# A change to a kernel

A Trainium2 kernel in raw Bass for eight cores. Each change is traced through the code before it is run; then its result is given, and at the end why.

## The inputs

From the reference program:

~~~python
D_MODEL = 1024
BATCH = 8
SEQ = 2048
DEPTH = 1
DEC_BATCH = 128
DEC_SEQ = 8
PAST_LEN = 16384
MIX_W = D_MODEL
LRU_W = MIX_W // 2
LRU_HEADS = 8
LRU_HD = LRU_W // LRU_HEADS
LRU_C = 8.0
CONV_W = 4
POOL_W = MIX_W - LRU_W
POOL_WINDOWS = (2, 4, 8, 16)
POOL_GROUPS = len(POOL_WINDOWS)
POOL_GW = POOL_W // POOL_GROUPS
POOL_BUF = max(POOL_WINDOWS) - 1
D_FF = ((8 * D_MODEL // 3 + 127) // 128) * 128
FFN_CONV_W = 3
EPS = 1e-6
def setup_inputs(seed: int = 0) -> dict:
    key = jax.random.key(seed)
    ks = iter(jax.random.split(key, 40))
    f32 = jnp.float32
    def nrm(shape, s):
        return jax.random.normal(next(ks), shape, f32) * s
    L = DEPTH
    a0 = jax.random.uniform(next(ks), (L, LRU_W), f32, 0.9, 0.999)
    s = a0 ** (1.0 / LRU_C)
    lam = jnp.log(s) - jnp.log1p(-s)
    return {
        "x_prompt": nrm((BATCH, SEQ, D_MODEL), 1.0),
        "x_sample": nrm((DEC_BATCH, DEC_SEQ, D_MODEL), 1.0),
        "c_prompt": nrm((BATCH, D_MODEL), 1.0),
        "c_sample": nrm((DEC_BATCH, D_MODEL), 1.0),
        "state_conv": nrm((L, DEC_BATCH, CONV_W - 1, LRU_W), 1.0),
        "state_lru": nrm((L, DEC_BATCH, LRU_W), 0.5),
        "state_pool": nrm((L, DEC_BATCH, POOL_BUF, POOL_W), 1.0),
        "state_ffn_conv": nrm((L, DEC_BATCH, FFN_CONV_W - 1, 2 * D_FF), 1.0),
        "w_ada": nrm((L, D_MODEL, 6 * D_MODEL), D_MODEL ** -0.5),
        "b_ada": nrm((L, 6 * D_MODEL), 0.01),
        "g_pre1": 1.0 + nrm((L, D_MODEL), 0.1),
        "w_in": nrm((L, D_MODEL, 2 * LRU_W + POOL_W), D_MODEL ** -0.5),
        "w_conv": nrm((L, CONV_W, LRU_W), CONV_W ** -0.5),
        "b_conv": nrm((L, LRU_W), 0.01),
        "w_a": nrm((L, LRU_HEADS, LRU_HD, LRU_HD), LRU_HD ** -0.5),
        "b_a": nrm((L, LRU_W), 0.01),
        "w_i": nrm((L, LRU_HEADS, LRU_HD, LRU_HD), LRU_HD ** -0.5),
        "b_i": nrm((L, LRU_W), 0.01),
        "lam": lam,
        "w_pool": nrm((L, POOL_GROUPS, POOL_GW, POOL_GW), POOL_GW ** -0.5),
        "pool_scale": 1.0 + nrm((L, POOL_W), 0.1),
        "w_out": nrm((L, LRU_W + POOL_W, D_MODEL), (LRU_W + POOL_W) ** -0.5),
        "g_post1": 1.0 + nrm((L, D_MODEL), 0.1),
        "g_pre2": 1.0 + nrm((L, D_MODEL), 0.1),
        "w_up": nrm((L, D_MODEL, 2 * D_FF), D_MODEL ** -0.5),
        "w_fconv": nrm((L, FFN_CONV_W, 2 * D_FF), FFN_CONV_W ** -0.5),
        "b_fconv": nrm((L, 2 * D_FF), 0.01),
        "w_down": nrm((L, D_FF, D_MODEL), D_FF ** -0.5),
        "g_post2": 1.0 + nrm((L, D_MODEL), 0.1),
    }
~~~

## The kernel

This version passes the check below. Parts that the changes do not touch are left out, as marked.

~~~python
import numpy as np
from contextlib import ExitStack
import concourse.bass as bass
import concourse.mybir as mybir
from concourse.bass_utils import run_bass_kernel_spmd
F32 = mybir.dt.float32
BF16 = mybir.dt.bfloat16
AF = mybir.ActivationFunctionType
ALU = mybir.AluOpType
NCORES = 8
D = 1024
SEQ = 2048
DFF = 2816
NJ = 22
TM = 512
NPT = SEQ // TM
NT = NPT + 1
# ... lines 18 to 21 left out
HS = 2 + SEQ
HB = HS + 160
HC = HB + 17
# ... lines 25 to 28 left out
V_CONV, V_GATE, V_PSC, V_FFN, V_BADA, V_INVC, NV = 0, 24, 40, 44, 220, 236, 296
SC, SL, SP_, PC, PL, PP, NSM = 0, 192, 256, 1216, 1228, 1232, 1292
# ... lines 31 to 43 left out
        self.sem = sem
        self.n = 0
    def inc(self, ins):
        ins.then_inc(self.sem, 1)
        self.n += 1
        return self.n
def nsub(k):
    return 1 if k == NPT else 4
def has(k, i=0):
    return 0 <= k < NT and i < nsub(k)
def turns(k):
    both = [(1, k + 1, 0), (1, k + 1, 1), (2, k - 1, 0), (2, k - 1, 1), (1, k + 1, 2), (1, k + 1, 3), (2, k - 1, 2), (2, k - 1, 3)]
    return [(n, t, i) for n, t, i in both if has(t, i)]
TURN = {key: n + 1 for n, key in enumerate(key for k in range(-1, NT + 1) for key in turns(k))}
def build_nc():
# ... lines 59 to 85 left out
    with ExitStack() as st:
        def at(name, off, shape, dt=F32):
            return nc.alloc_sbuf_tensor_at("sb_" + name, list(shape), dt, offset=BASE + off)
        def sem(name):
            return st.enter_context(nc.semaphore(name))
        vecs = at("vecs", 0, [128, NV])
        dvec = at("dvec", 1184, [128, 32])
# ... lines 93 to 96 left out
        stM = at("stM", 2080, [128, NSM])
# ... lines 98 to 100 left out
        w_out_sb = at("w_out_sb", 68160, [128, 8, 1024], BF16)
        wg_sb = at("wg_sb", 84544, [128, 8, 128], BF16)
        wpool_sb = at("wpool_sb", 86592, [128, 4, 128], BF16)
        SC1 = at("SC1", 87616, [128, 1024])
# ... lines 105 to 112 stand in the diff
        junk = at("junk", 137600, [128, 1024], BF16)
        hT = at("hT", 140864, [128, 8, TM], BF16)
        thr = at("thr", 149056, [128, 4, TM])
        thi = at("thi", 157248, [128, 4, TM])
# ... lines 117 to 124 stand in the diff
        stage = at("stage", 7936, [128, 2, 8, 1024], BF16)
        bada = at("bada", 40960, [12, 512])
        silu = at("silu", 2080, [128, 8, 17], BF16)
# ... lines 128 to 145 left out
        ps = st.enter_context(nc.psum_tensor("ps", [128, 8, 512], F32))
        d_vecs, d_cst, d_bada, d_sel, d_stm, d_stf = [sem("d_" + n) for n in ("vecs", "cst", "bada", "sel", "stm", "stf")]
        d_gb = [sem("d_gb%d" % i) for i in range(2)]
        d_ada = [sem("d_ada%d" % i) for i in range(2)]
        d_win = [sem("d_win%d" % i) for i in range(2)]
        d_wg, d_wpool, d_wout = sem("d_wg"), sem("d_wpool"), sem("d_wout")
        d_xn = [sem("d_xn%d" % i) for i in range(2)]
        d_x0 = [sem("d_x0%d" % i) for i in range(2)]
        d_xr = [sem("d_xr%d" % i) for i in range(2)]
        d_x1 = [sem("d_x1%d" % i) for i in range(2)]
        d_ms = [sem("d_ms%d" % i) for i in range(2)]
        d_mS1, d_mG, d_mS2 = sem("d_mS1"), sem("d_mG"), sem("d_mS2")
        d_wu = [sem("d_wu%d" % i) for i in range(4)]
        d_wdA, d_wdB, d_G2, d_so = sem("d_wdA"), sem("d_wdB"), sem("d_G2"), sem("d_so")
        d_xl = [sem("d_xl%d" % i) for i in range(4)]
        d_y = [sem("d_y%d" % i) for i in range(4)]
        d_ylast = sem("d_ylast")
        p_ada, p_bin, p_be, p_bc, p_T, p_P, p_X, p_B, p_Gt, p_Z, p_W, p_U, p_D = [
# ... lines 164 to 173 stand in the diff
            o = V_FFN + (h * NJ + j) * 4 + k
            return vecs[:, o:o + 1]
        def hb_gate(gate, q):
            return dvec[:, gate * 4 + q: gate * 4 + q + 1]
        def hcl(q):
            return dvec[:, 12 + q: 13 + q]
# ... lines 180 to 182 left out
        vg3 = vecs[:, V_GATE:V_GATE + 16].rearrange("p (q k) -> p q k", k=4)
        dv4 = dvec[:, 0:16].rearrange("p (k q) -> p k q", q=4)
        def seqs(k):
            return (128, 16, 8) if k == NPT else (TM, 1, TM)
        def v3(ap2d, k):
            return ap2d.rearrange("p (s w) -> p s w", s=seqs(k)[1])
# ... lines 189 to 197 stand in the diff
            return xs if k == NPT else xp[k * TM + i * 128: k * TM + (i + 1) * 128, :]
        def bank2(lo):
            return ps[:, lo:lo + 2, :].rearrange("p a b -> p (a b)")
        def x_rows(k, i):
            if k == 0 and i >= 2:
                return x0b[:, i - 2, :], d_x0[i - 2], 16
            return xn[:, i % 2, :], d_xn[i % 2], 16 * (2 * k + i // 2 if k else 1)
# ... lines 205 to 211 stand in the diff
        def ada_bank(pi):
            return {1: 7, 2: 4, 3: 6}.get(pi, 0)
        def wide_bank(pi):
            return {2: 2, 3: 6}.get(pi, 0)
        def last_turn(k):
            return max(TURN[key] for kk in range(-1, k + 1) for key in turns(kk))
        def u_ji(n):
            j, r = divmod(n, NT)
# ... lines 220 to 243 left out
        def pe_prog(pe):
            need = Need(pe)
            def ada(pi):
# ... lines 247 to 266 left out
                for half in range(2):
                    pe.matmul(ps[0:17, lo + half, :], lhsT=sel[:, 2 * PARTS[pi] + half, :], rhs=bada[:, :], start=True, stop=False)
                    for k in range(8):
                        ins = pe.matmul(ps[0:17, lo + half, :], lhsT=silu[:, k, :], rhs=stage[:, pi % 2, k, half * 512:(half + 1) * 512],
                                        start=False, stop=(k == 7))
                ins.then_inc(p_ada, 1)
            def shift_in(b):
# ... lines 274 to 277 left out
                for c in ((0, 1, 2, 3, 4, 5, 6, 7), (8, 9, 10, 11))[b]:
                    for k in range(8):
                        ins = pe.matmul(ps[:, (6, 0)[b], (c % 8) * 17:(c % 8 + 1) * 17], lhsT=w_in_sb[:, c, k, :], rhs=shT[:, k, :], start=(k == 0), stop=(k == 7))
                ins.then_inc(p_bin, 1)
            def bcast(pi):
                lo = wide_bank(pi)
                need(v_oh, 1)
                need(v_ada, pi + 1)
                for half in range(2):
                    ins = pe.matmul(ps[:, lo + half, :], lhsT=onerow[:, :], rhs=rt[0:17, ROWS[pi] % 2, half * 512:(half + 1) * 512], start=True, stop=True)
                ins.then_inc(p_bc, 1)
            def P(k, g):
                N = seqs(k)[0]
                need(d_win[1], 16)
                need(a_gg, 4 * k + 3 + g // 2)
                for kk in range(8):
                    ins = pe.matmul(ps[:, 2 + g, 0:N], lhsT=w_in_sb[:, 8 + g, kk, :], rhs=hT[:, kk, 0:N], start=(kk == 0), stop=(kk == 7))
                ins.then_inc(p_P, 1)
            def Q(k, q):
                N = seqs(k)[0]
                need(d_win[0], 16)
                if q < 2:
# ... lines 300 to 306 stand in the diff
                for half, sg in ((0, p_X), (1, p_B)):
                    for kk in range(8):
                        ins = pe.matmul(ps[:, 2 + 2 * (q % 2) + half, 0:N], lhsT=w_in_sb[:, 4 * half + q, kk, :], rhs=hT[:, kk, 0:N],
                                        start=(kk == 0), stop=(kk == 7))
                    ins.then_inc(sg, 1)
            def gates(k, q):
                N = seqs(k)[0]
                need(d_wg, 16)
                pe.wait_ge(g_xcb, 4 * k + q + 1)
                need(v_bin, 1)
                need(a_th, 4 * k + q)
# ... lines 318 to 336 stand in the diff
                need(a_Z, 4 * k + 4)
                need(v_mix, 4 * k + 4)
# ... lines 339 to 351 stand in the diff
                kind, k, i = key
                n = TURN[key]
                need(a_id, 1)
                if kind == 1:
                    pe.wait_ge(v_n1, sub(k, i) + 1)
                else:
                    pe.wait_ge(v_n2, sub(k, i) + 1)
                need(a_T, n - 2)
                if k == 1 and kind == 1:
                    need(v_bin, 2)
                if k == 0 and kind == 1:
                    need(a_bc, 1)
                elif key == (2, NPT, 0):
                    need(v_c, 2)
                else:
                    it = k - 1 if kind == 1 else k + 1
                    if it >= 1:
                        need(v_rw, sub(it - 1, 0) + 1)
                tb = turn_bank(n)
                slot = 2 * (kind - 1) + i % 2
                for c in range(8):
                    ins = pe.transpose(out=tb[:, c * 128:(c + 1) * 128], in_=hb[:, slot, c * 128:(c + 1) * 128], identity=identb[:])
                ins.then_inc(p_T, 1)
# ... lines 375 to 381 stand in the diff
                        ins = pe.matmul(ps[:, 4 + h, 0:17], lhsT=wu[:, 0, kk, h, :], rhs=h2T[:, kk, HB:HC], start=(kk == 0), stop=(kk == 7))
                ins.then_inc(p_be, 1)
            def U(n):
                j, i = u_ji(n)
                c0, N = u_cols(i)
                need(d_wu[j % 4], 16 * (j // 4 + 1))
                need(g_ms, 1)
                need(a_T, TURN[2, i, 3] if i < NPT else len(TURN))
# ... lines 390 to 396 stand in the diff
                if n == 3:
                    need(v_rw, NS)
                for h in range(2):
                    need(v_c, 2 * (n - 4) + h + 1)
                    if is_mixed(n - 4):
                        need(v_hs, u_ji(n - 4)[0] + 1)
                    for kk in range(8):
                        ins = pe.matmul(ps[:, 2 * (n % 4) + h, 0:N], lhsT=wu[:, j % 4, kk, h, :], rhs=h2T[:, kk, c0:c0 + N], start=(kk == 0), stop=(kk == 7))
                    ins.then_inc(p_U, 1)
            def Dn(i):
# ... lines 407 to 412 left out
                if i == NS - 1:
                    for half in range(2):
                        for j in range(NJ):
                            wd = wdA[:, j, :] if j < NWA else wdB[:, j - NWA, :]
                            ins = pe.matmul(ps[:, r + half, :], lhsT=fT[:, j, i * 128:(i + 1) * 128], rhs=wd[:, half * 512:(half + 1) * 512],
# ... lines 418 to 420 left out
                for j in range(NJ):
# ... lines 422 to 424 left out
                    for half in range(2):
                        ins = pe.matmul(ps[:, r + half, :], lhsT=fT[:, j, i * 128:(i + 1) * 128], rhs=wd[:, half * 512:(half + 1) * 512],
# ... lines 427 to 432 left out
            for k in range(NT + 1):
                if k < NT:
# ... lines 435 to 449 left out
                    P(k, 2)
                    P(k, 3)
                    if k == 0:
# ... lines 453 to 470 stand in the diff
                    bcast(3)
                    ada(4)
            shift_up()
            for n in range(4):
                U(n)
            T((2, NPT, 0))
# ... lines 477 to 480 left out
        def act_prog(act):
            need = Need(act)
            ch = Step(a_ch)
# ... lines 484 to 488 left out
            def norm1(k, i0):
                if not has(k, i0):
                    return
                n = min(2, nsub(k) - i0)
                for i in range(i0, i0 + n):
                    rows, done, cnt = x_rows(k, i)
                    need(a_ch, ch.n)
                    act.wait_ge(done, cnt)
                    c = ch.inc(act.activation(out=junk[:], in_=rows, func=AF.Square, accum_out=stat(S_N1, sub(k, i))))
                rstd(S_N1, sub(k, i0), n, c, a_r1)
            def sqW(k, i):
                if not has(k, i):
                    return
                s = sub(k, i)
                act.wait_ge(p_W, s + 1)
                need(a_ch, ch.n)
                c = ch.inc(act.activation(out=junk[:], in_=bank2(w_bank(k, i)), func=AF.Square, accum_out=stat(S_W, s)))
                rstd(S_W, s, 1, c, a_rW)
            def norm2(k, i):
                if not has(k, i):
                    return
                s = sub(k, i)
                act.wait_ge(v_x1, s + 1)
                need(a_ch, ch.n)
                c = ch.inc(act.activation(out=junk[:], in_=xr[:, i % 2, :], func=AF.Square, accum_out=stat(S_N2, s)))
                rstd(S_N2, s, 1, c, a_r2)
            def evT(key):
# ... lines 516 to 520 left out
                src = turn_bank(n).rearrange("p (c t) -> p c t", c=8)
                if kind == 1:
                    need(p_P, 4 * k)
                    act.copy(out=hT[:, :, i * 128:(i + 1) * 128], in_=src).then_inc(a_T, 1)
                elif k < NPT:
                    need(p_ada, 6)
                    c0 = 2 + k * TM + i * 128
                    act.copy(out=h2T[:, :, c0:c0 + 128], in_=src).then_inc(a_T, 1)
                else:
                    need(g_ms, 1)
                    dst = h2T[:, :, HS:HB].rearrange("p c (s w) -> p c s w", w=10)
                    for c in range(8):
                        ins = act.copy(out=dst[:, c, :, 2:10], in_=src[:, c, :].rearrange("p (s w) -> p s w", w=8))
                    ins.then_inc(a_T, 1)
            def spread(pi, dst):
                act.wait_ge(p_bc, WIDE[pi] + 1)
                act.copy(out=dst[:], in_=bank2(wide_bank(pi))).then_inc(a_bc, 1)
# ... lines 538 to 552 stand in the diff
                need(v_xc, 4 * k + q - 1)
                need(g_tc, 4 * k + q - 1)
                b = 2 + 2 * (q % 2)
                if k < NPT:
                    need(v_bin, 1)
                    act.activation(out=extc[:, q % 2, 3:3 + TM], in_=ps[:, b, :], func=AF.Identity, bias=bF[:, q, 0:1])
                else:
                    act.wait_ge(v_sb, 2 * q + 1)
# ... lines 561 to 563 left out
                act.activation(out=xc[:, q, 0:N], in_=ps[:, b, 0:N], func=AF.Identity, scale=v_conv(q, 3),
                               bias=dvec[:, 24 + q:25 + q] if k < NPT else v_conv(q, 4)).then_inc(a_xc, 1)
                act.wait_ge(p_B, 4 * k + q + 1)
                if k == NPT:
                    act.wait_ge(v_sb, 2 * q + 2)
                act.activation(out=gg[:, q, 0:N], in_=ps[:, b + 1, 0:N], func=AF.Gelu_apprx_tanh,
                               bias=bF[:, 4 + q, 0:1] if k < NPT else 0.0).then_inc(a_gg, 1)
            def tanh(k, q):
                N = seqs(k)[0]
# ... lines 573 to 576 left out
                act.activation(out=thi[:, q, 0:N], in_=ps[:, 7, 0:N], func=AF.Tanh, scale=0.5, bias=hb_gate(1, q)).then_inc(a_th, 1)
            def decay(k, q):
                if not has(k):
                    return
                N = seqs(k)[0]
                act.wait_ge(a_th, 4 * k + q + 1)
                act.activation(out=thr[:, q, 0:N], in_=thr[:, q, 0:N], func=AF.Exp, scale=hcl(q), bias=hcl(q)).then_inc(a_a, 1)
            def mult(k, p):
                if not has(k):
                    return
                N = seqs(k)[0]
                act.wait_ge(g_a2, 4 * k + 2 * p + 2)
                m = mbuf[:, 2 * p:2 * p + 2, 0:N]
                c = ch.inc(act.activation(out=m, in_=m, func=AF.Ln, scale=-1.0, bias=1.0))
                act.wait_ge(a_ch, c)
                act.activation(out=m, in_=m, func=AF.Exp, scale=0.5, bias=LOGHALF).then_inc(a_em, 1)
# ... lines 593 to 600 stand in the diff
                act.activation(out=silu[:], in_=cT, func=AF.Silu).then_inc(a_silu, 1)
                act.copy(out=identb[:], in_=cst[:, C_ID:C_ID + 128]).then_inc(a_id, 1)
            def setup2():
                act.wait_ge(d_vecs, 16)
                c = ch.inc(act.activation(out=dvec[:, 16:20], in_=vg3[:, :, 2], func=AF.Exp, scale=-1.0))
                act.wait_ge(a_ch, c)
                act.activation(out=dvec[:, 20:24], in_=dvec[:, 16:20], func=AF.Ln, scale=1.0, bias=1.0).then_inc(a_dv, 1)
            def shifted_bias(j):
# ... lines 609 to 617 left out
                for h in range(2):
                    src = ps[:, r + h, o:o + 1]
                    act.activation(out=beff[:, j % 2, h:h + 1], in_=src, func=AF.Identity, scale=wsum[:, h, j:j + 1], bias=v_ffn(h, j, 3)).then_inc(a_be, 1)
            def conv0(n):
# ... lines 622 to 624 left out
                for h in range(2):
# ... lines 626 to 628 left out
                    if i == NPT:
                        need(v_hw, j + 1)
                        bias = v_ffn(h, j, 3)
# ... lines 632 to 673 left out
            for k in range(NT):
# ... lines 675 to 680 left out
                tanh(k, 2)
                evP(k, 0)
                evP(k, 1)
# ... lines 684 to 709 stand in the diff
                evT((1, k + 1, 3))
                evT((2, k - 1, 2))
                evT((2, k - 1, 3))
# ... lines 713 to 733 left out
            act.wait_ge(v_F, NS + 1)
            act.dma_start(out=ys[:, 512:1024], in_=x1l[:, (NS - 1) % 4, 512:1024]).then_inc(d_ylast, 16)
            act.wait_ge(d_ylast, 16)
        def dve_prog(v):
            need = Need(v)
            ch = Step(v_ch)
            def setup():
# ... lines 741 to 752 stand in the diff
                v.tensor_scalar(out=dv4[:, 3, :], in0=dvec[:, 20:24], scalar1=-4.0, scalar2=None, op0=ALU.mult).then_inc(v_dv, 1)
            def ev_ada(pi):
                v.wait_ge(p_ada, pi + 1)
                lo = ada_bank(pi)
                if pi in ROWS:
                    src = ps[0:17, lo:lo + 2, :].rearrange("p a b -> p (a b)")
# ... lines 759 to 764 left out
                    if pi in (0, 3):
                        v.scalar_tensor_tensor(out=out, in0=src, scalar=1.0, in1=xr[0:17, r % 2, :], op0=ALU.add, op1=ALU.mult).then_inc(v_ada, 1)
# ... lines 767 to 770 left out
                src = ps[:, lo, 0:136].rearrange("p (c s) -> p c s", c=8)
                o = V_BADA + (0 if pi == 1 else 8)
                bias = vecs[:, o:o + 8].unsqueeze(2).to_broadcast([128, 8, 17])
                v.tensor_tensor(out=shT[:] if pi == 1 else sh2T[:], in0=src, in1=bias, op=ALU.add).then_inc(v_ada, 1)
            def ev_bin(b):
# ... lines 776 to 783 left out
                v.wait_ge(v_ch, c)
                v.tensor_tensor(out=dvec[:, 24:28], in0=dvec[:, 24:28], in1=taps[:, :, 4], op=ALU.add).then_inc(v_bin, 1)
            def seq_bias(c, bank, done, cnt):
                v.wait_ge(done, cnt)
                p3 = v3(ps[:, bank, 0:128], NPT)
                v.tensor_tensor(out=p3, in0=p3, in1=bF[:, c, 1:17].unsqueeze(2).to_broadcast([128, 16, 8]), op=ALU.add).then_inc(v_sb, 1)
            def n1(k, i):
                if not has(k, i):
# ... lines 792 to 795 left out
                else:
                    need(a_bc, 1)
# ... lines 798 to 833 stand in the diff
                x3 = v3(xc[:, q, 0:N], k)
                v.wait_ge(a_xc, 4 * k + q + 1)
                v.wait_ge(g_hc, 4 * k + q + 1)
                c = ch.inc(v.scalar_tensor_tensor(out=x3, in0=ev[:, :, 0:TS], scalar=v_conv(q, 0), in1=x3, op0=ALU.mult, op1=ALU.add))
                v.wait_ge(v_ch, c)
                c = ch.inc(v.scalar_tensor_tensor(out=x3, in0=ev[:, :, 1:1 + TS], scalar=v_conv(q, 1), in1=x3, op0=ALU.mult, op1=ALU.add))
                v.wait_ge(v_ch, c)
                v.scalar_tensor_tensor(out=x3, in0=ev[:, :, 2:2 + TS], scalar=v_conv(q, 2), in1=x3, op0=ALU.mult, op1=ALU.add).then_inc(v_xc, 1)
            def btA(k, q):
                if not has(k):
                    return
                N = seqs(k)[0]
                v.wait_ge(a_th, 4 * k + q + 1)
                need(v_xc, 4 * k + q + 1)
                ch.inc(v.scalar_tensor_tensor(out=thi[:, q, 0:N], in0=thi[:, q, 0:N], scalar=1.0, in1=xc[:, q, 0:N], op0=ALU.add, op1=ALU.mult))
            def btB(k, q):
                if not has(k):
                    return
                N, Sq, TS = seqs(k)
# ... lines 853 to 862 left out
                v.wait_ge(v_ch, c)
                ch.inc(v.tensor_tensor(out=b3[:, :, 0], in0=b3[:, :, 0], in1=tmp, op=ALU.add))
                v.memset(a3[:, :, 0], 0.0).then_inc(v_bt, 1)
            def scan(k, q):
                if not has(k):
                    return
                N = seqs(k)[0]
                v.wait_ge(v_bt, 4 * k + q + 1)
                need(g_hs, 4 * (k - 1) + q + 1)
                init = stM[:, PL + q:PL + q + 1] if k < NPT else 0.0
                v.tensor_tensor_scan(out=xc[:, q, 0:N], data0=thr[:, q, 0:N], data1=thi[:, q, 0:N], initial=init, op0=ALU.mult, op1=ALU.add).then_inc(v_hr, 1)
            def mix(k, q):
                if not has(k):
                    return
                N = seqs(k)[0]
# ... lines 878 to 884 stand in the diff
                s = sub(k, i)
                v.wait_ge(a_rW, s + 1)
                need(*((d_mG, 16) if k == NPT else (a_bc, 2)))
                if s >= 2:
                    need(v_x1, s - 1)
                else:
                    need(d_ms[i % 2], 32)
                    need(p_bc, 3)
                v.scalar_tensor_tensor(out=rt[:, i % 2, :], in0=bank2(w_bank(k, i)), scalar=stat(S_W, s), in1=G1s if k == NPT else G1[:], op0=ALU.mult, op1=ALU.mult).then_inc(v_rw, 1)
                v.wait_ge(v_rw, s + 1)
                v.wait_ge(d_xr[i % 2], 16 * (2 * k + i // 2 + 1))
                v.tensor_tensor(out=xr[:, i % 2, :], in0=rt[:, i % 2, :], in1=xr[:, i % 2, :], op=ALU.add).then_inc(v_x1, 1)
            def n2(k, i):
                if not has(k, i):
                    return
                s = sub(k, i)
                v.wait_ge(a_r2, s + 1)
                need(v_x1, s + 1)
                need(*((d_mS2, 16) if k == NPT else (a_bc, 3)))
                if s >= 2:
                    need(p_T, TURN[(2, k, i - 2) if i >= 2 else (2, k - 1, i + 2)])
                v.scalar_tensor_tensor(out=hb[:, 2 + i % 2, :], in0=xr[:, i % 2, :], scalar=stat(S_N2, s), in1=SC2s[:] if k == NPT else SC2[:], op0=ALU.mult, op1=ALU.mult).then_inc(v_n2, 1)
# ... lines 907 to 959 left out
            v.memset(stM[:, PC:NSM], 0.0).then_inc(v_init, 1)
            setup2()
            for k in range(NT):
# ... lines 963 to 967 left out
                    if k == 0 and q == 2:
                        ev_bin(1)
# ... lines 970 to 996 stand in the diff
                if k == 0:
                    ev_ada(2)
                n1(k + 1, 2)
                n1(k + 1, 3)
                n2(k - 1, 2)
                n2(k - 1, 3)
# ... lines 1003 to 1013 left out
        def pool_prog(g):
            need = Need(g)
# ... lines 1016 to 1041 stand in the diff
                if k < NPT:
                    need(g_tc, 4 * (k - 1) + q + 1)
                    src = stM[:, PC + q * 3: PC + q * 3 + 3].rearrange("p (s r) -> p s r", s=1)
                else:
                    need(d_stm, 16)
                    src = stM[:, SC + q * 48: SC + (q + 1) * 48].rearrange("p (s r) -> p s r", r=3)
                g.tensor_copy(out=conv3(k, q)[:, :, 0:3], in_=src).then_inc(g_hc, 1)
            def tail_c(k, q):
                TS = seqs(k)[2]
                g.wait_ge(a_xc, 4 * k + q + 1)
                g.wait_ge(g_hc, 4 * k + q + 1)
                if k < NPT:
                    dst = stM[:, PC + q * 3: PC + q * 3 + 3].rearrange("p (s r) -> p s r", s=1)
                else:
                    dst = stM[:, SC + q * 48: SC + (q + 1) * 48].rearrange("p (s r) -> p s r", r=3)
                g.tensor_copy(out=dst, in_=conv3(k, q)[:, :, TS:TS + 3]).then_inc(g_tc, 1)
            def xcast(k, q):
                N = seqs(k)[0]
# ... lines 1060 to 1062 left out
            def decay2(k, q):
                if not has(k):
                    return
                N = seqs(k)[0]
# ... lines 1067 to 1098 left out
            g.dma_start(out=wpool_sb[:].rearrange("p k n -> p (k n)"), in_=wpool_d).then_inc(d_wpool, 16)
            ada(2)
            ada(3)
            g.dma_start(out=w_out_sb[:].rearrange("p k n -> p (k n)"), in_=w_out).then_inc(d_wout, 16)
            for k in range(NT):
                if k == 2:
                    g.wait_ge(p_ada, 6)
                    g.wait_ge(v_ada, 5)
                    g.memset(h2T[:, :, HS:HB], 0.0)
                    for r in range(2):
                        g.tensor_scalar(out=h2T[:, :, r], in0=sh2T[:, :, 0], scalar1=-1.0, scalar2=None, op0=ALU.mult)
# ... lines 1110 to 1117 stand in the diff
                tail_c(k, 1)
                halo_c(k, 2)
                halo_c(k, 3)
                xcast(k, 2)
# ... lines 1122 to 1133 stand in the diff
                    decay2(k, q)
                if k == 0:
                    ada(5)
# ... lines 1137 to 1153 left out
        def sp_prog(sp):
# ... lines 1155 to 1225 left out
                load_xn(k + 2, 1)
            sp.wait_ge(v_bt, 4 * NT)
            sp.wait_ge(p_Gt, 4 * NT)
# ... lines 1229 to 1235 stand in the diff
            sample_rows(G2[:, 1, :], 3, d_G2)
            def load_x1(i):
                if i >= 4:
                    sp.wait_ge(d_y[i % 4], 16 * (i // 4))
# ... lines 1240 to 1242 left out
                sp.dma_start(out=x1l[:, i % 4, :], in_=x1scr[i]).then_inc(d_xl[i % 4], 16)
            for i in range(4):
                load_x1(i)
            sp.wait_ge(v_hs, NJ)
            sp.dma_start(out=st_out[:, NSM:NST], in_=stF[:].rearrange("p h j s r -> p (h j s r)")).then_inc(d_so, 16)
            for i in range(NS):
                sp.wait_ge(v_F, i + 1)
# ... lines 1250 to 1273 left out
    vecs = np.zeros((128, NV), f32)
# ... lines 1275 to 1326 left out
        core = cst.copy()
# ... lines 1328 to 1365 left out
~~~

## The check

Each version is built for the chip and then run in the instruction-level simulator with its race detector on. The run must end, and the outputs must be finite and agree with the reference within bounds. A version can fail by a data race, a semaphore race, a deadlock, NaN or inf, wrong values, a read of memory that it has not written, or a refusal by the build. The simulator fills memory that was never written with NaN and refuses most reads of bytes that still belong to an earlier tile.

## Change 1, to the kernel above

~~~diff
--- before.py
+++ after.py
@@ -105,8 +105,8 @@
         SC2 = at("SC2", 91712, [128, 1024])
         G1 = at("G1", 95808, [128, 1024])
         hb = at("hb", 99904, [128, 4, 1024], BF16)
-        mixT = at("mixT", 108096, [128, 8, TM], BF16)
-        pzin = at("pzin", 116288, [128, 4, TM], BF16)
+        mixL = at("mixL", 108096, [128, 4, TM], BF16)
+        mixZ = at("mixZ", 112192, [128, 2, 4, TM], BF16)
         gg = at("gg", 120384, [128, 4, TM])
         xc = at("xc", 128576, [128, 4, TM])
         bF = at("bF", 136768, [128, 12, 17])
@@ -117,8 +117,11 @@
         mbuf = at("mbuf", 165440, [128, 4, TM])
         xcb = at("xcb", 173632, [128, 2, TM], BF16)
         extc = at("extc", 175680, [128, 2, 516])
-        extp = at("extp", 179808, [128, 2, 528])
-        pAB = at("pAB", 184032, [128, 2, 528])
+        pu = at("pu", 179808, [128, 4, 544], BF16)
+        wpn = at("wpn", 184160, [128, 4, 128], BF16)
+        f15 = at("f15", 185184, [128, 4, 32])
+        t15 = at("t15", 185696, [128, 2, 32])
+        pz15 = at("pz15", 185952, [128, 4, 16], BF16)
         xr = at("xr", 188256, [128, 2, 1024])
         xn = at("xn", 196448, [128, 2, 1024])
         rt = at("rt", 204640, [128, 2, 1024])
@@ -164,10 +167,10 @@
             sem("p_" + n) for n in ("ada", "bin", "be", "bc", "T", "P", "X", "B", "Gt", "Z", "W", "U", "D")]
         a_ch, a_silu, a_bc, a_be, a_dv, a_id, a_P, a_xc, a_gg, a_th, a_a, a_em, a_rW, a_r2, a_r1, a_T, a_Z, a_acc, a_gelu, a_rF = [
             sem("a_" + n) for n in ("ch", "silu", "bc", "be", "dv", "id", "P", "xc", "gg", "th", "a", "em", "rW", "r2", "r1", "T", "Z", "acc", "gelu", "rF")]
-        v_ch, v_init, v_oh, v_dv, v_ada, v_bin, v_sb, v_n1, v_xc, v_pz, v_bt, v_hr, v_mix, v_rw, v_x1, v_n2, v_hw, v_hs, v_c, v_FS, v_F = [
-            sem("v_" + n) for n in ("ch", "init", "oh", "dv", "ada", "bin", "sb", "n1", "xc", "pz", "bt", "hr", "mix", "rw", "x1", "n2", "hw", "hs", "c", "FS", "F")]
-        g_hc, g_hp, g_tc, g_tp, g_xcb, g_a2, g_hs, g_ms, g_f = [
-            sem("g_" + n) for n in ("hc", "hp", "tc", "tp", "xcb", "a2", "hs", "ms", "f")]
+        v_ch, v_init, v_oh, v_f15, v_dv, v_ada, v_bin, v_sb, v_n1, v_xc, v_pz, v_bt, v_hr, v_mix, v_rw, v_x1, v_n2, v_hw, v_hs, v_c, v_FS, v_F = [
+            sem("v_" + n) for n in ("ch", "init", "oh", "f15", "dv", "ada", "bin", "sb", "n1", "xc", "pz", "bt", "hr", "mix", "rw", "x1", "n2", "hw", "hs", "c", "FS", "F")]
+        g_hc, g_hp, g_tc, g_tp, g_wn, g_xcb, g_a2, g_hs, g_ms, g_f = [
+            sem("g_" + n) for n in ("hc", "hp", "tc", "tp", "wn", "xcb", "a2", "hs", "ms", "f")]
         def v_conv(q, k):
             return vecs[:, V_CONV + q * 6 + k: V_CONV + q * 6 + k + 1]
         def v_ffn(h, j, k):
@@ -189,9 +192,10 @@
         def conv3(k, q):
             N, Sq, TS = seqs(k)
             return v3(extc[:, q % 2, 0:Sq * (3 + TS)], k)
-        def pool3(k, g):
-            N, Sq, TS = seqs(k)
-            return v3(extp[:, g % 2, 0:Sq * (15 + TS)], k)
+        def pool_rows(k, g, shift):
+            if k < NPT:
+                return pu[:, g, 16 - shift:16 - shift + TM]
+            return pu[:, g, 0:384].rearrange("p (s w) -> p s w", w=24)[:, :, 16 - shift:24 - shift]
         def sub(k, i):
             return 4 * k + i
         def src_x(k, i):
@@ -205,7 +209,7 @@
         def turn_bank(n):
             return ps[:, n % 2, :].bitcast(BF16)
         def w_bank(k, i):
-            return 6 if k == NPT else (0, 6, 2, 4)[i]
+            return 6 if k == NPT else (0, 2, 4, 6)[i]
         PARTS = (1, 0, 2, 4, 3, 5)
         ROWS = {0: 0, 2: 1, 3: 2, 5: 3}
         WIDE = {0: 0, 2: 1, 3: 2}
@@ -300,7 +304,7 @@
                     need(a_T, max(TURN[1, k, i] for i in range(nsub(k))))
                     if k == 1:
                         need(a_bc, 2)
-                    need(v_rw, sub(k - 2, 3) + 1)
+                    need(v_rw, sub(k - 2, 1 + q) + 1)
                     need(a_P, 4 * k)
                 else:
                     need(a_gg, 4 * k + q - 1)
@@ -318,19 +322,32 @@
                 need(a_Z, 4 * k)
                 if k == 1:
                     need(a_bc, 3)
-                need(v_rw, sub(k - 2, 1) + 1)
+                need(v_rw, sub(k - 2, 3) + 1)
                 for gate in range(2):
                     ins = pe.matmul(ps[:, 6 + gate, 0:N], lhsT=wg_sb[:, 2 * q + gate, :], rhs=xcb[:, q % 2, 0:N], start=True, stop=True)
                 ins.then_inc(p_Gt, 1)
             def Z(k, g):
                 N = seqs(k)[0]
+                w = 2 ** (g + 1)
                 need(d_wpool, 16)
-                pe.wait_ge(v_pz, 4 * k + g + 1)
+                need(g_wn, 4)
+                need(g_hp, 4 * k + g + 1)
+                pe.wait_ge(a_P, 4 * k + g + 1)
                 need(a_th, 4 * k + 4)
-                if k >= 1:
-                    need(v_rw, sub(k - 1, 1) + 1)
+                need(v_rw, sub(k - 2, 3) + 1)
                 need(a_Z, 4 * k + g - 1)
-                pe.matmul(ps[:, 6 + g % 2, 0:N], lhsT=wpool_sb[:, g, :], rhs=pzin[:, g, 0:N], start=True, stop=True).then_inc(p_Z, 1)
+                bank = ps[:, 6 + g % 2, :]
+                if k == 0:
+                    need(v_pz, g + 1)
+                    pe.matmul(bank[:, 0:15], lhsT=wpool_sb[:, g, :], rhs=pz15[:, g, 0:15], start=True, stop=True)
+                    lo = 15
+                    for t in range(w):
+                        pe.matmul(bank[:, lo:N], lhsT=wpool_sb[:, g, :], rhs=pu[:, g, 16 + lo - t:16 - t + N], start=(t == 0), stop=False)
+                    pe.matmul(bank[:, lo:N], lhsT=wpn[:, g, :], rhs=pu[:, g, 16 + lo:16 + N], start=False, stop=True).then_inc(p_Z, 1)
+                    return
+                for t in range(w):
+                    pe.matmul(bank[:, 0:N], lhsT=wpool_sb[:, g, :], rhs=pool_rows(k, g, t), start=(t == 0), stop=False)
+                pe.matmul(bank[:, 0:N], lhsT=wpn[:, g, :], rhs=pool_rows(k, g, 0), start=False, stop=True).then_inc(p_Z, 1)
             def W(k, i):
                 lo = w_bank(k, i)
                 need(d_wout, 16)
@@ -339,13 +356,14 @@
                 if lo == 0:
                     need(a_T, last_turn(k))
                     need(v_ada, 6)
-                elif lo == 6:
-                    need(a_th, 4 * min(k + 1, NT - 1) + 4)
-                else:
-                    need(a_P, 4 * min(k + 1, NT - 1) + 4)
+                elif lo < 6:
+                    need(a_P, 4 * min(k + 1, NT - 1) + lo)
+                else:
+                    need(a_Z, 4 * min(k + 1, NT - 1) + 4)
                 for half in range(2):
                     for kk in range(8):
-                        ins = pe.matmul(ps[:, lo + half, :], lhsT=mixT[:, kk, i * 128:(i + 1) * 128], rhs=w_out_sb[:, kk, half * 512:(half + 1) * 512],
+                        rows = mixL[:, kk, :] if kk < 4 else mixZ[:, k % 2, kk - 4, :]
+                        ins = pe.matmul(ps[:, lo + half, :], lhsT=rows[:, i * 128:(i + 1) * 128], rhs=w_out_sb[:, kk, half * 512:(half + 1) * 512],
                                         start=(kk == 0), stop=(kk == 7))
                 ins.then_inc(p_W, 1)
             def T(key):
@@ -375,7 +393,7 @@
             def shift_up():
                 need(d_wu[0], 16)
                 need(g_ms, 1)
-                need(v_rw, sub(NPT - 1, 3) + 1)
+                need(v_rw, sub(NPT - 1, 2) + 1)
                 need(a_P, 4 * NT)
                 for h in range(2):
                     for kk in range(8):
@@ -390,7 +408,7 @@
                 if n == 0:
                     need(a_T, TURN[2, NPT - 1, 3])
                 if n == 1:
-                    need(v_rw, sub(NPT - 1, 3) + 1)
+                    need(v_rw, sub(NPT - 1, 1) + 1)
                     need(a_P, 4 * NT)
                 if n == 2:
                     need(a_be, 3)
@@ -453,18 +471,17 @@
                         ada(2)
                     if k == 1:
                         ada(5)
-                for i in range(4):
+                for i in (0, 1):
                     if has(k - 1, i):
                         W(k - 1, i)
                 if k < NT:
-                    first = [key for key in turns(k) if key[2] < 2]
-                    rest = [key for key in turns(k) if key[2] >= 2]
-                    for key in first:
-                        T(key)
                     for g in range(4):
                         Z(k, g)
-                    for key in rest:
-                        T(key)
+                for i in (2, 3):
+                    if has(k - 1, i):
+                        W(k - 1, i)
+                for key in turns(k):
+                    T(key)
                 if k == 0:
                     bcast(2)
                     ada(3)
@@ -538,15 +555,23 @@
             def evP(k, g):
                 N, Sq, TS = seqs(k)
                 act.wait_ge(p_P, 4 * k + g + 1)
-                need(v_pz, 4 * k + g - 1)
-                need(g_tp, 4 * k + g - 1)
-                need(v_init, 1)
+                need(g_hp, 4 * k + g + 1)
+                src = ps[:, 2 + g, 0:N]
                 if k < NPT:
                     need(v_bin, 2)
-                    act.activation(out=extp[:, g % 2, 15:15 + TM], in_=ps[:, 2 + g, :], func=AF.Identity, bias=bF[:, 8 + g, 0:1]).then_inc(a_P, 1)
+                    shift = bF[:, 8 + g, 0:1]
+                    if k == 0:
+                        need(v_f15, 1)
+                        act.activation(out=f15[:, g, 16:32], in_=src[:, 0:16], func=AF.Identity, bias=shift)
+                    if k == NPT - 1:
+                        need(v_init, 1)
+                        act.activation(out=stM[:, PP + g * 15:PP + (g + 1) * 15], in_=src[:, TM - 15:TM], func=AF.Identity, bias=shift)
+                    act.activation(out=pool_rows(k, g, 0), in_=src, func=AF.Identity, bias=shift).then_inc(a_P, 1)
                 else:
                     act.wait_ge(v_sb, 8 + g + 1)
-                    act.copy(out=pool3(k, g)[:, :, 15:15 + TS], in_=v3(ps[:, 2 + g, 0:N], k)).then_inc(a_P, 1)
+                    need(g_tp, g + 1)
+                    act.copy(out=stM[:, SP_ + g * 240: SP_ + (g + 1) * 240].rearrange("p (s r) -> p s r", r=15)[:, :, 7:15], in_=v3(src, k))
+                    act.copy(out=pool_rows(k, g, 0), in_=v3(src, k)).then_inc(a_P, 1)
             def evQ(k, q):
                 N, Sq, TS = seqs(k)
                 act.wait_ge(p_X, 4 * k + q + 1)
@@ -593,8 +618,8 @@
             def evZ(k, g):
                 N = seqs(k)[0]
                 act.wait_ge(p_Z, 4 * k + g + 1)
-                need(p_W, sub(k - 1, nsub(max(k - 1, 0)) - 1) + 1)
-                act.activation(out=mixT[:, 4 + g, 0:N], in_=ps[:, 6 + g % 2, 0:N], func=AF.Identity, scale=vecs[:, V_PSC + g: V_PSC + g + 1]).then_inc(a_Z, 1)
+                need(p_W, sub(k - 2, 3) + 1)
+                act.activation(out=mixZ[:, k % 2, g, 0:N], in_=ps[:, 6 + g % 2, 0:N], func=AF.Identity, scale=dvec[:, 28 + g: 29 + g]).then_inc(a_Z, 1)
             def setup():
                 act.wait_ge(d_cst, 16)
                 cT = cst[:, C_CT:C_CT + 136].rearrange("p (k s) -> p k s", k=8)
@@ -684,26 +709,24 @@
                 tanh(k, 3)
                 evP(k, 2)
                 evP(k, 3)
-                decay(k, 0)
-                decay(k, 1)
+                for q in range(4):
+                    decay(k, q)
                 sqW(k - 1, 0)
-                decay(k, 2)
-                decay(k, 3)
+                mult(k, 0)
                 sqW(k - 1, 1)
-                mult(k, 0)
+                mult(k, 1)
                 norm1(k + 1, 0)
-                mult(k, 1)
+                for g in range(4):
+                    evZ(k, g)
+                sqW(k - 1, 2)
+                norm2(k - 1, 0)
                 evT((1, k + 1, 0))
                 evT((1, k + 1, 1))
-                norm2(k - 1, 0)
+                sqW(k - 1, 3)
                 norm2(k - 1, 1)
-                sqW(k - 1, 2)
-                norm1(k + 1, 2)
-                sqW(k - 1, 3)
                 evT((2, k - 1, 0))
                 evT((2, k - 1, 1))
-                for g in range(4):
-                    evZ(k, g)
+                norm1(k + 1, 2)
                 norm2(k - 1, 2)
                 norm2(k - 1, 3)
                 evT((1, k + 1, 2))
@@ -741,12 +764,15 @@
                 c = ch.inc(v.memset(onerow[:], 0.0))
                 v.wait_ge(v_ch, c)
                 v.memset(onerow[0:1, :], 1.0).then_inc(v_oh, 1)
+                v.memset(f15[:], 0.0).then_inc(v_f15, 1)
             def setup2():
                 v.wait_ge(d_vecs, 16)
                 taps = vecs[:, V_FFN:V_FFN + 176].rearrange("p (h j k) -> p h j k", h=2, k=4)
                 c = ch.inc(v.tensor_tensor(out=wsum[:], in0=taps[:, :, :, 0], in1=taps[:, :, :, 1], op=ALU.add))
                 v.wait_ge(v_ch, c)
                 v.tensor_tensor(out=wsum[:], in0=wsum[:], in1=taps[:, :, :, 2], op=ALU.add)
+                for g in range(4):
+                    v.tensor_scalar(out=dvec[:, 28 + g:29 + g], in0=vecs[:, V_PSC + g:V_PSC + g + 1], scalar1=1.0 / 2 ** (g + 1), scalar2=None, op0=ALU.mult)
                 v.tensor_scalar(out=dv4[:, 0, :], in0=vg3[:, :, 0], scalar1=0.5, scalar2=None, op0=ALU.mult)
                 v.tensor_scalar(out=dv4[:, 1, :], in0=vg3[:, :, 1], scalar1=0.5, scalar2=None, op0=ALU.mult).then_inc(v_dv, 1)
                 v.wait_ge(a_dv, 1)
@@ -798,36 +824,25 @@
                 if sub(k, i) >= 2:
                     need(p_T, TURN[(1, k, i - 2) if i >= 2 else (1, k - 1, i + 2)])
                 v.scalar_tensor_tensor(out=hb[:, i % 2, :], in0=x_rows(k, i)[0], scalar=stat(S_N1, sub(k, i)), in1=SC1[:], op0=ALU.mult, op1=ALU.mult).then_inc(v_n1, 1)
-            def pool_adds(k, g):
-                N, Sq, TS = seqs(k)
+            def pool_first(g):
                 w = 2 ** (g + 1)
-                W = 15 + TS
-                e3 = pool3(k, g)
-                v.wait_ge(a_P, 4 * k + g + 1)
-                v.wait_ge(g_hp, 4 * k + g + 1)
-                need(v_ch, ch.n)
-                need(v_pz, 4 * k + g)
-                cur = e3
+                v.wait_ge(a_P, g + 1)
+                need(v_pz, g)
+                cur = f15[:, g, :]
                 lo = 16 - w
                 for l in range(1, g + 2):
                     sh = 2 ** (l - 1)
                     lo = lo + sh
-                    n3 = v3(pAB[:, l % 2, 0:Sq * W], k)
-                    c = ch.inc(v.tensor_tensor(out=n3[:, :, lo:W], in0=cur[:, :, lo:W], in1=cur[:, :, lo - sh:W - sh], op=ALU.add))
+                    nxt = t15[:, l % 2, :]
+                    c = ch.inc(v.tensor_tensor(out=nxt[:, lo:32], in0=cur[:, lo:32], in1=cur[:, lo - sh:32 - sh], op=ALU.add))
                     v.wait_ge(v_ch, c)
-                    cur = n3
-                need(p_Z, 4 * (k - 1) + g + 1)
-                ins = v.scalar_tensor_tensor(out=v3(pzin[:, g, 0:N], k), in0=cur[:, :, 15:15 + TS], scalar=1.0 / w, in1=e3[:, :, 15:15 + TS],
-                                             op0=ALU.mult, op1=ALU.subtract)
-                if k > 0:
-                    ins.then_inc(v_pz, 1)
-                    return
-                c = ch.inc(ins)
+                    cur = nxt
+                t = t15[:, g % 2, 0:15]
+                c = ch.inc(v.tensor_tensor(out=t, in0=cur[:, 16:31], in1=vecs[:, V_INVC + g * 15: V_INVC + (g + 1) * 15], op=ALU.mult))
                 v.wait_ge(v_ch, c)
-                p15 = pAB[:, g % 2, 0:15]
-                c = ch.inc(v.tensor_tensor(out=p15, in0=cur[:, 0, 15:30], in1=vecs[:, V_INVC + g * 15: V_INVC + (g + 1) * 15], op=ALU.mult))
+                c = ch.inc(v.tensor_tensor(out=t, in0=t, in1=f15[:, g, 16:31], op=ALU.subtract))
                 v.wait_ge(v_ch, c)
-                v.tensor_tensor(out=pzin[:, g, 0:15], in0=p15, in1=e3[:, 0, 15:30], op=ALU.subtract).then_inc(v_pz, 1)
+                v.tensor_scalar(out=pz15[:, g, 0:15], in0=t, scalar1=float(w), scalar2=None, op0=ALU.mult).then_inc(v_pz, 1)
             def conv(k, q):
                 N, Sq, TS = seqs(k)
                 ev = conv3(k, q)
@@ -878,7 +893,7 @@
                 v.wait_ge(v_hr, 4 * k + q + 1)
                 need(a_gg, 4 * k + q + 1)
                 need(p_W, sub(k - 1, nsub(max(k - 1, 0)) - 1) + 1)
-                v.tensor_tensor(out=mixT[:, q, 0:N], in0=xc[:, q, 0:N], in1=gg[:, q, 0:N], op=ALU.mult).then_inc(v_mix, 1)
+                v.tensor_tensor(out=mixL[:, q, 0:N], in0=xc[:, q, 0:N], in1=gg[:, q, 0:N], op=ALU.mult).then_inc(v_mix, 1)
             def resid(k, i):
                 if not has(k, i):
                     return
@@ -970,27 +985,28 @@
                 if k == NPT:
                     for g in range(4):
                         seq_bias(8 + g, 2 + g, p_P, 4 * k + g + 1)
-                for g in range(4):
-                    pool_adds(k, g)
+                if k == 0:
+                    for g in range(4):
+                        pool_first(g)
+                for q in range(4):
+                    btA(k, q)
                 if k == 1:
                     ev_ada(5)
                 resid(k - 1, 0)
-                for q in range(4):
-                    btA(k, q)
-                resid(k - 1, 1)
                 btB(k, 0)
                 btB(k, 1)
                 scan(k, 0)
                 scan(k, 1)
+                resid(k - 1, 1)
                 n1(k + 1, 0)
                 n1(k + 1, 1)
                 btB(k, 2)
                 btB(k, 3)
-                n2(k - 1, 0)
-                n2(k - 1, 1)
                 scan(k, 2)
                 scan(k, 3)
+                n2(k - 1, 0)
                 resid(k - 1, 2)
+                n2(k - 1, 1)
                 resid(k - 1, 3)
                 for q in range(4):
                     mix(k, q)
@@ -1016,26 +1032,22 @@
             def ada(pi):
                 need(p_ada, pi - 1)
                 g.dma_start(out=stage[:, pi % 2], in_=w_ada[PARTS[pi]].rearrange("k p n -> p k n")).then_inc(d_ada[pi % 2], 16)
+            def neg_pool(c):
+                need(d_wpool, 16)
+                g.tensor_scalar(out=wpn[:, c, :], in0=wpool_sb[:, c, :], scalar1=-float(2 ** (c + 1)), scalar2=None, op0=ALU.mult).then_inc(g_wn, 1)
             def halo_p(k, c):
-                need(v_init, 1)
-                need(v_pz, 4 * k + c - 1)
+                if k == 0:
+                    g.memset(pu[:, c, 0:16], 0.0).then_inc(g_hp, 1)
+                    return
+                need(p_Z, 4 * (k - 1) + c + 1)
                 if k < NPT:
-                    need(g_tp, 4 * (k - 1) + c + 1)
-                    src = stM[:, PP + c * 15: PP + (c + 1) * 15].rearrange("p (s r) -> p s r", s=1)
-                else:
-                    need(d_stm, 16)
-                    need(g_tp, 4 * k + c - 1)
-                    src = stM[:, SP_ + c * 240: SP_ + (c + 1) * 240].rearrange("p (s r) -> p s r", r=15)
-                g.tensor_copy(out=pool3(k, c)[:, :, 0:15], in_=src).then_inc(g_hp, 1)
-            def tail_p(k, c):
-                TS = seqs(k)[2]
-                g.wait_ge(a_P, 4 * k + c + 1)
-                g.wait_ge(g_hp, 4 * k + c + 1)
-                if k < NPT:
-                    dst = stM[:, PP + c * 15: PP + (c + 1) * 15].rearrange("p (s r) -> p s r", s=1)
-                else:
-                    dst = stM[:, SP_ + c * 240: SP_ + (c + 1) * 240].rearrange("p (s r) -> p s r", r=15)
-                g.tensor_copy(out=dst, in_=pool3(k, c)[:, :, TS:TS + 15]).then_inc(g_tp, 1)
+                    need(a_P, 4 * (k - 1) + c + 1)
+                    g.tensor_copy(out=pu[:, c, 1:16], in_=pu[:, c, TM + 1:TM + 16]).then_inc(g_hp, 1)
+                    return
+                need(d_stm, 16)
+                st3 = stM[:, SP_ + c * 240: SP_ + (c + 1) * 240].rearrange("p (s r) -> p s r", r=15)
+                g.tensor_copy(out=pu[:, c, 0:384].rearrange("p (s w) -> p s w", w=24)[:, :, 1:16], in_=st3).then_inc(g_hp, 1)
+                g.tensor_copy(out=st3[:, :, 0:7], in_=st3[:, :, 8:15]).then_inc(g_tp, 1)
             def halo_c(k, q):
                 need(v_init, 1)
                 need(v_xc, 4 * k + q - 1)
@@ -1110,8 +1122,8 @@
                     g.tensor_copy(out=h2T[:, :, HB:HC], in_=sh2T[:]).then_inc(g_ms, 1)
                 halo_c(k, 0)
                 halo_c(k, 1)
-                halo_p(k, 0)
-                halo_p(k, 1)
+                for c in range(4):
+                    halo_p(k, c)
                 xcast(k, 0)
                 tail_c(k, 0)
                 xcast(k, 1)
@@ -1122,12 +1134,9 @@
                 tail_c(k, 2)
                 xcast(k, 3)
                 tail_c(k, 3)
-                tail_p(k, 0)
-                tail_p(k, 1)
-                halo_p(k, 2)
-                halo_p(k, 3)
-                tail_p(k, 2)
-                tail_p(k, 3)
+                if k == 0:
+                    for c in range(4):
+                        neg_pool(c)
                 if k == 0:
                     ada(4)
                 for q in range(4):
@@ -1229,7 +1238,7 @@
             sp.wait_ge(g_tc, 4 * NT)
             sp.dma_start(out=stF[:].rearrange("p h j s r -> p (h j s r)"), in_=stf_in).then_inc(d_stf, 16)
             sp.wait_ge(g_hs, 4 * NT)
-            sp.wait_ge(g_tp, 4 * NT)
+            sp.wait_ge(a_P, 4 * NT)
             sp.dma_start(out=st_out[:, 0:NSM], in_=stM[:]).then_inc(d_so, 16)
             sp.wait_ge(p_U, 2 * NU)
             sp.dma_start(out=G2[:, 0, :], in_=modscr[3, 0:1, :].to_broadcast([128, D])).then_inc(d_G2, 16)
~~~

### Trace

1. The diff, hunk by hunk.
- Tiles: `mixT`, `pzin`, `extp`, `pAB` go; `mixL`, `mixZ` (two slots by k % 2), `pu`, `wpn`, `f15`, `t15`, `pz15` come.
- Semaphores `v_f15` and `g_wn` are added.
- `pool3` becomes `pool_rows`; `w_bank` goes from (0, 6, 2, 4) to (0, 2, 4, 6).
- `Q` and `gates` wait on other `v_rw` counts.
- `Z` becomes w + 1 accumulating matmuls, with a split at column 15 for k = 0.
- `W` gets new bank waits and two lhsT tiles. `shift_up` and `U(1)` get new `v_rw` counts.
- The PE loop becomes W 0 and 1, then Z, then W 2 and 3, then all of `turns(k)`.
- `evP` and `evZ` are rewritten; the ACT loop is reordered.
- DVE: `f15` memset, `dvec[:, 28:32]`, `pool_first` for k = 0, `mixL`, a new loop order.
- Pool: `neg_pool`, a new `halo_p`, no `tail_p`. SP waits on `a_P` instead of `g_tp`.

2. Space. `mixL` runs 108096 to 112192, and `mixZ` adds 2·4·512·2 = 8192 to reach 120384, where `gg` starts. `pu` is 4·544·2 = 4352, ending at 184160; `wpn` 1024 to 185184; `f15` 512 to 185696; `t15` 256 to 185952; `pz15` 128 to 186080, below `xr` at 188256. No overlap among these.

3. `pu` contents. For k = 0 Pool clears columns 0:16. ACT writes 16:528. For k ≥ 1 the widest shift is 15, so the lowest column read is 1. For k = 1..3 Pool copies 513:528 to 1:16 after `need(p_Z, 4 * (k - 1) + c + 1)` and the matching `a_P`. ACT overwrites 16:528 only after `need(g_hp, 4 * k + g + 1)`, which stands behind that `p_Z`. For k = 4 there are 16 rows of 24: history at 1:16, tokens at 16:24, and shifts read 1:24. All written before use.

4. Sample pool state. Does ACT write `stM` rows 7:15 while Pool still copies 8:15 down? `need(g_tp, g + 1)` closes it, since `g_tp` is raised by the shifting copy. That copy reads 8:15 and writes 0:7, which are disjoint, and each Pool core works on its own 16 partitions in order, so its earlier read of the old rows is not disturbed by another core.

5. The values of Z. For k ≥ 1 the sum is w_pool times (window sum − w·u), scaled in `evZ` by `dvec[:, 28 + g]` = scale / w. That equals mean − u. For k = 0 columns 0:15 use `pz15`, multiplied by w, so the same scale holds. The `start=True` at 0:15 clears the bank's bits, as the Trainium skill's PSUM page states; the second `start=True` on 15:512 clears again, but the first group is a single finished matmul and its data stays. Sound.

6. Banks. `Q(k, 0)` writes 2 and 3 and waits for `v_rw` of W(k−2, 1); `Q(k, 1)` writes 4 and 5 and waits for W(k−2, 2): these match the new `w_bank`. `gates` and `Z` on 6 and 7 wait for W(k−2, 3). `W(k−1, 3)` on 6 waits `a_Z` 4k + 4. `W(k−1, 1)` waits `a_P` 4k + 2, which covers banks 2 and 3; `W(k−1, 2)` waits 4k + 4. Each reuse has its eviction.

7. `mixL` and `mixZ`. `mix(k)` waits for the last `p_W` of k − 1, so late W(k−1, 2) and W(k−1, 3) still see the old `mixL`. `evZ(k)` writes the other `mixZ` slot and waits for W(k−2, 3). These hold.

8. Middle trip, k = 2, for cycles. PE: W(1,0), W(1,1), Z(2,0..3), W(1,2), W(1,3), the turns. ACT reaches `evZ` after `sqW(1, 0)` and `sqW(1, 1)`, both fed by W's ahead of Z on PE. `sqW(1, 2)` comes after `evZ`. On DVE `resid(1, 2)` follows `n2(1, 0)`, which waits for `norm2(1, 0)`; on ACT that follows `sqW(1, 2)`, fed by PE after Z. No circle. First trip: `Z(0, 0)` waits `g_wn` 4; Pool raises it after `xcast(0, 3)` and `tail_c(0, 3)`, ahead of `ada(4)`. No circle in the printed lines.

9. Last trip of the PE loop. The loop is `for k in range(NT + 1)`, so k = 5 runs. The old code issued its turns inside `if k < NT:`. The new lines `for key in turns(k):` and `T(key)` stand at the indentation of `for i in (2, 3):`, outside that `if`. What is `turns(5)`? Keys (1, 6, i) fail `has`; (2, 4, 0) passes, because 4 < 5 and 0 < `nsub(4)` = 1; the rest fail. The list is [(2, 4, 0)], that is, `(2, NPT, 0)`. So k = 5 issues `T((2, NPT, 0))`, which the old code did not do there.

10. The same transpose still stands after the loop: `shift_up()`, four `U(n)`, then `T((2, NPT, 0))`. Is the early copy harmless? In `T`, k = 4 and kind 2, so neither `k == 0 and kind == 1` nor `k == 1 and kind == 1` applies, and `elif key == (2, NPT, 0): need(v_c, 2)` does. `turns` gives 34 keys, so n = 34 and `turn_bank(34)` is bank 0, the bank of `U(0)` (`2 * (n % 4) + h` = 0 and 1). The wait is meant to follow U(0)'s eviction.

11. Who raises `v_c` to 2? `U(n)` reuses banks 0 and 1 at n = 4 after `need(v_c, 2 * (n - 4) + h + 1)`, that is 1 and 2, so the first two counts are the convolution of unit 0, reading U(0)'s output after `p_U`. The incrementing line is left out, but every printed use counts it per half unit of U. `U(0)` is issued on PE only after the loop. The PE queue stops in this T in trip k = 5, so U(0) is never issued, `v_c` stays at 0, and PE waits for ever.

12. Could the wait be dropped by `Need`, whose body is left out? No printed wait before k = 5 asks for `v_c`, so there is no earlier value that could cover it. Another wait in this T, `a_T` at 32, can be met, but `v_c` cannot.

13. Weighing. The pool rewrite, bank moves and new waits hold in the printed lines. The moved turn loop adds one trip at k = NT, where PE waits on work that stands behind it in its own queue. No schedule avoids this, and no earlier race was found. The forecast is a hang, with PE stuck in `T((2, NPT, 0))` before `shift_up`.

Verdict before the run: it deadlocks (chance of passing: 3 in 100).

### Result

The version failed with a data race.

~~~text
RaceCondition: Single-core race (core 0)
WRITE(sb_stM_49) without proper synchronization with prior op READ(sb_stM_49) which is Pool instruction #122, but this WRITE is only synchronized with Pool instructions through #115.
Prior Instruction I-8740 :  PL TensorCopy out=[dt.bfloat16@sb_pu_72_set+1:[[2176, 128], [24, 16], [1, 15]]] in=[dt.float32@sb_stM_49_set+256:[[1292, 128], [1, 240]]]  update:S[g_hp]++1
Current Instruction I-8741 :  PL TensorCopy out=[dt.float32@sb_stM_49_set+256:[[1292, 128], [15, 16], [1, 7]]] in=[dt.float32@sb_stM_49_set+264:[[1292, 128], [15, 16], [1, 7]]]  update:S[g_tp]++1
~~~

## Trying a fix

In `halo_p(4, 0)` the first Pool copy, I-8740, Pool #122, reads 240 columns of `stM` from 256, and the next one, I-8741, writes seven of each 15. The writer knows Pool completions only through #115; no wait on the first copy's `g_hp` stands between them. Step 4 relied on each Q7 core working in order, but consecutive Pool instructions need a completion wait here. The change set this off with the added line `g.tensor_copy(out=st3[:, :, 0:7], ...)`. The repair must hold that write until `g_hp` reaches 4 * k + c + 1; `g_tp` and ACT's later write then stay as they are. Steps 9 to 11 found a second fault, which this stop comes too early to show: `T((2, NPT, 0))` in trip 5 waits for `v_c` 2 ahead of `U(0)`. The turn loop must again be confined to k < NT.

~~~diff
--- before.py
+++ after.py
@@ -481,6 +481,7 @@
                     if has(k - 1, i):
                         W(k - 1, i)
-                for key in turns(k):
-                    T(key)
+                if k < NT:
+                    for key in turns(k):
+                        T(key)
                 if k == 0:
                     bcast(2)
@@ -1048,4 +1049,5 @@
                 st3 = stM[:, SP_ + c * 240: SP_ + (c + 1) * 240].rearrange("p (s r) -> p s r", r=15)
                 g.tensor_copy(out=pu[:, c, 0:384].rearrange("p (s w) -> p s w", w=24)[:, :, 1:16], in_=st3).then_inc(g_hp, 1)
+                g.wait_ge(g_hp, 4 * k + c + 1)
                 g.tensor_copy(out=st3[:, :, 0:7], in_=st3[:, :, 8:15]).then_inc(g_tp, 1)
             def halo_c(k, q):
~~~

`g_hp` is raised once per (k, c), so 4 * k + c + 1 is exactly the count after the first copy, already issued; the wait cannot block. With the guard, `T((2, NPT, 0))` is issued once, after `U(0)`, and `p_T` rises 34 times as `TURN` expects. No tile or semaphore is added. The remaining risk is a later race in left-out lines over the new tiles, or bf16 rounding of `pu`; neither shows in the printed lines. Chance of passing: 77 in 100.

The patched version passed the check.

The run confirms that the two edits together pass; the patched version was not run on a chip. For the check the wait cures the race: it holds the second sample copy of each group, and whatever stands behind it on Pool's queue, until the first copy has completed. On a chip the wait likely changes no result, so this half of the patch serves the check. Pool gives up their overlap, and no part of the change is lost. The `g_hp` wait was not tried without the guard on the turn loop, so the run does not prove the hang that the guard removes. The line that raises `v_c` is left out, so that hang rests on the printed waits for `v_c`. The printed lines show no other place to mend.

## Why change 1 failed

The deciding rule comes from the message: for two Pool instructions that touch the same bytes, the later of which writes them, issue order on the queue does not count as order; a wait that covers the earlier one's completion, or an explicit drain between the two, is needed. Before the change, `tail_p` held `g.wait_ge(g_hp, 4 * k + c + 1)` ahead of its write to this state.

The turn loop has its own rule: a wait on an in-order queue cannot be met by work issued behind it. The old loop kept its turns inside `if k < NT:`.

A chip is likely unharmed by the race (not run). Both copies start at partition 0 over 128 partitions. The Trainium skill's page "GPSIMD Engine Reference" says that a core starts the next instruction after finishing its share of the last one; only partitions served by a different core are exposed. Here each core overwrites only what it has itself read.

On a chip. Only the checker objects to this; by the code and the pages no harm to the result on a chip follows (not run).

The trace in hindsight. Step 4 went wrong: "each Pool core works on its own 16 partitions in order, so its earlier read of the old rows is not disturbed by another core". That argues about the chip and assumes that the race detector accepts the same order. The removed `tail_p` would have shown otherwise, since it waited for `g_hp` although `halo_p` reads those rows on the same engine. `tail_c` still has the matching wait on `g_hc`. Step 4 never listed the wait that went with the removed block.

Step 13's "The pool rewrite, bank moves and new waits hold in the printed lines" is therefore false for the pool rewrite. Its "no earlier race was found" passed over the pair that step 4 had cleared, so the forecast named the wrong first failure: the copies run in trip k = 4, before the hang forecast for k = 5.

Neither run shows the hang of steps 9 to 12: the first stopped before that trip, and the patched version puts the turns under `if k < NT:`.

To carry over. When a Pool instruction overwrites bytes that an earlier Pool instruction reads, see that a wait covering the earlier one's completion, or an explicit drain, stands between them, also where a change removes the helper that held that wait; the race detector does not accept Pool issue order in its place.
